# A change to a kernel

A Trainium2 kernel in Tile. Each change is traced through the code before it is run; then its result is given, and at the end why.

## The inputs

From the reference program:

~~~python
D_MODEL = 1024
BATCH = 1
SEQ = 512
DEPTH = 1
MEM_LEN = 256
POOL_WIDTH = D_MODEL // 2
POOL_WINDOWS = (2, 4, 8, 16)
POOL_GROUPS = len(POOL_WINDOWS)
POOL_GROUP_WIDTH = POOL_WIDTH // POOL_GROUPS
DIFF_HEADS = 4
DIFF_HEAD_DIM = 64
DIFF_V_DIM = 2 * DIFF_HEAD_DIM
Q_WIDTH = DIFF_HEADS * 2 * DIFF_HEAD_DIM
ATTN_WIDTH = DIFF_HEADS * DIFF_V_DIM
MIX_WIDTH = POOL_WIDTH + ATTN_WIDTH
IN_PROJ_WIDTH = POOL_WIDTH + 2 * Q_WIDTH + ATTN_WIDTH + MIX_WIDTH
Q_BLOCK = 128
ROPE_THETA = 10000.0
CROSS_HEADS = 4
CROSS_HEAD_DIM = D_MODEL // CROSS_HEADS
D_FF = 4 * D_MODEL
NORM_EPS = 1e-6
NEG_BIG = -1e30
kernel_name = "hybrid_pool_diffattn_gated_block"
_drawn_inputs = setup_inputs
def setup_inputs(seed: int = 0) -> dict:
    key = jax.random.key(seed)
    ks = jax.random.split(key, 24)
    f32 = jnp.float32
    def nrm(k, shape, scale):
        return jax.random.normal(k, shape, f32) * scale
    def gain(k, shape):
        return 1.0 + 0.02 * jax.random.normal(k, shape, f32)
    L = DEPTH
    return {
        "x": jax.random.normal(ks[0], (BATCH, SEQ, D_MODEL), f32),
        "mem": jax.random.normal(ks[1], (BATCH, MEM_LEN, D_MODEL), f32),
        "g_mix": gain(ks[2], (L, D_MODEL)),
        "w_in": nrm(ks[3], (L, D_MODEL, IN_PROJ_WIDTH), D_MODEL ** -0.5),
        "w_pool": nrm(ks[4], (L, POOL_GROUPS, POOL_GROUP_WIDTH, POOL_GROUP_WIDTH), POOL_GROUP_WIDTH ** -0.5),
        "pool_scale": gain(ks[5], (L, POOL_WIDTH)),
        "lambda_q1": nrm(ks[6], (L, DIFF_HEAD_DIM), 0.1),
        "lambda_k1": nrm(ks[7], (L, DIFF_HEAD_DIM), 0.1),
        "lambda_q2": nrm(ks[8], (L, DIFF_HEAD_DIM), 0.1),
        "lambda_k2": nrm(ks[9], (L, DIFF_HEAD_DIM), 0.1),
        "g_subln": gain(ks[10], (L, DIFF_V_DIM)),
        "w_out": nrm(ks[11], (L, MIX_WIDTH, D_MODEL), MIX_WIDTH ** -0.5),
        "g_cross": gain(ks[12], (L, D_MODEL)),
        "g_mem": gain(ks[13], (L, D_MODEL)),
        "w_cq": nrm(ks[14], (L, D_MODEL, D_MODEL), D_MODEL ** -0.5),
        "w_ckv": nrm(ks[15], (L, D_MODEL, 2 * D_MODEL), D_MODEL ** -0.5),
        "w_co": nrm(ks[16], (L, D_MODEL, D_MODEL), D_MODEL ** -0.5),
        "g_mlp": gain(ks[17], (L, D_MODEL)),
        "w_up": nrm(ks[18], (L, D_MODEL, D_FF), D_MODEL ** -0.5),
        "w_down": nrm(ks[19], (L, D_FF, D_MODEL), D_FF ** -0.5),
        "g_final": gain(ks[20], (D_MODEL,)),
    }
def setup_inputs(seed=0):
    import zlib
    import numpy as np
    out = dict(_drawn_inputs(seed))
    spreads = {}
    factors = {'g_mix': 4.334,
     'pool_scale': 8.0,
     'lambda_q1': 6.903,
     'lambda_k2': 8.0,
     'g_subln': 24.222,
     'g_cross': 8.0,
     'g_mem': 8.0,
     'g_mlp': 12.853,
     'g_final': 8.795}
    for name, (base, spread) in spreads.items():
        noise = np.random.default_rng([zlib.crc32(name.encode()), seed]).standard_normal(out[name].shape)
        drawn = base * np.exp(spread * noise) if base else spread * noise
        out[name] = jnp.asarray(drawn.astype(out[name].dtype))
    for name, factor in factors.items():
        out[name] = (out[name] * factor).astype(out[name].dtype)
    return out
~~~

## The kernel

This version passes the check below. Parts that the changes do not touch are left out, as marked.

~~~python
import heapq
import math
from contextlib import ExitStack, nullcontext
import numpy as np
import concourse.bass as bass
import concourse.tile as tile
from concourse import mybir
from concourse._compat import with_exitstack
F32 = mybir.dt.float32
F32R = mybir.dt.float32r
AF = mybir.ActivationFunctionType
ALU = mybir.AluOpType
AX = mybir.AxisListType
P = 128
T = 512
D = 1024
KC = D // P
NT = T // P
M = 256
MT = M // P
FF = 4096
NG = FF // (P * KC)
H = 4
EPS = 1e-6
LAM_INIT = 0.8 - 0.6 * math.exp(-0.3 * 0)
WINDOWS = (2, 4, 8, 16)
PAD = 16
START, SPACE, SOFTMAX, ATTEND, FINISH, POOLING = 20, 6, 15, 3, 6, 23
MEMIN, EARLY, LATE = 16, [4, 5, 6, 0, 1], [2, 7, 3]
WARM = 8
ON_POOL = (1, 3, 5, 7), (1, 3, 5)
STAT1, STATM, TURN = 16, 20, 5
RIGHT_START, RIGHT_SPACE = 12, 10
CO_ORDER = 0, 4, 1, 5, 2, 6, 3, 7
PARTS = "A11", "A12", "A21", "A22"
ORDER = "A11", "A12", "s1", "s2", "s3", "A22", "s4"
CHAIN_ORDER = "A11", "s3", "s2", "A12", "s1", "A22", "s4"
CHAIN_LIST = "A11", "s3", "s1", "s2", "A12", "A22", "s4"
FIRST_ORDER = "A11", "s1", "A12", "s2", "s3", "A22", "s4"
DOWN_ORDER = "A11", "s1", "s2", "A12", "s3", "s4", "A22"
PLAN = "k0 q0 q1 k1 q2 q3 g4 k2 g5 g6 k3 g7 u0 u1 u2 u3 g0 g1 g2 g3"
G_MIX, G_CROSS, G_MEM, G_MLP, PSCALE, GSUB, LAMS = 0, 8, 16, 24, 32, 36, 37
NG_COL = LAMS
NVEC = 4 * 64
COS, SIN, MASK, RCNT = 0, 512, 1024, 1536
NCST = RCNT + 4 * PAD
@with_exitstack
def block_kernel(ctx: ExitStack, tc: tile.TileContext, x0g, xT, memT, wv, wm, wst, wcq, wdn, wckv, wpool, vecs, csts, idn, gfin, out):
    nc = tc.nc
    ctx.enter_context(tc.manual_schedule(engines={mybir.EngineType.PE}))
    pool = ctx.enter_context(tc.tile_pool(name="sb", bufs=1))
    first, early = ExitStack(), ExitStack()
    stage = first.enter_context(tc.tile_pool(name="stage", bufs=1))
    apool = early.enter_context(tc.tile_pool(name="early", bufs=1))
    mid, late = {}, {}
    psum = ctx.enter_context(tc.tile_pool(name="ps", bufs=1, space=bass.MemoryType.PSUM))
# ... lines 57 to 63 left out
    def nm(s):
        uid[0] += 1
        return f"{s}_{uid[0]}"
    EARLY_TAGS = ("at", "gate", "padu", "pad", "cst")
    STAGE_TAGS = ("tmp", "ss", "rstd", "rrow", "rscr", "ssm", "mrstd")
    LATE_TAGS = ("tmp", "mraw", "mhl", "sums", "few", "raws")
    MID_TAGS = ("mfac", "mraw")
    def sb(tag, shape, bufs, dt=F32):
        if tag in MID_TAGS and not late:
            return mid["pool"].tile(shape, dt, tag=tag, name=nm(tag), bufs=bufs)
        if tag in STAGE_TAGS and not late:
            return stage.tile(shape, dt, tag=tag, name=nm(tag), bufs=bufs)
        p = apool if tag in EARLY_TAGS else late["pool"] if tag in LATE_TAGS else pool
        return p.tile(shape, dt, tag=tag, name=nm(tag), bufs=bufs)
    def tmp(dt=F32):
        return sb("tmp", [P, T], 3 if late else 10, dt)
    def small(n=1):
        return sb("small", [P, 4], 24)[:, :n]
    def pair(tag, bufs):
        return sb(tag, [P, 2, T], bufs, F32R)
    def ps(tag, bufs):
        return psum.tile([P, T], F32, tag=tag, name=nm(tag), bufs=bufs)
    def acc():
        return ps("acc", 2)
    def f(ap):
        return ap.bitcast(F32)
    V = nc.vector
    G = nc.gpsimd
    WPOOL = ()
    ROPE_E, MERGE_E, MLO_E, ZLO_E = G, G, G, G
    S = nc.scalar
    def mm3(o, lh, ll, rh, rl, start, stop, free=False):
        nc.tensor.matmul(o, lh, rh, start=start, stop=False, skip_group_check=free)
        nc.tensor.matmul(o, lh, rl, start=False, stop=False, skip_group_check=free)
        nc.tensor.matmul(o, ll, rh, start=False, stop=stop, skip_group_check=free)
    def split(hi, lo, src, eng=V):
        S.copy(hi, src)
        eng.tensor_tensor(lo, src, f(hi), op=ALU.subtract)
    home = sb("vx", [P, 608], 1)
    vx = home[:, :NG_COL + T]
    vec = vx[:, :NG_COL]
    cst = sb("cst", [P, NCST], 1)
    FIRST = NG_COL + M
# ... lines 107 to 123 left out
    def add(src):
        blocks.append(src)
        return len(blocks) - 1
    raw, ready, made = {}, {}, set()
    def fetch(key, src, tag, bufs):
        if key not in raw:
            raw[key] = sb(tag, [P, D], bufs)
            nc.sync.dma_start(raw[key], src)
        return raw[key]
    def part(key, name):
        n = PARTS.index(name)
        if key[0] == "dn":
            return wdn[KC * key[1] + 2 * n + key[3]]
        return (wcq if key[0] == "cq" else wst)[4 * key[1] + n]
    def sibling(key, name):
        return key[:2] + (name,) + key[3:]
    def load(i):
# ... lines 141 to 143 left out
        if isinstance(key, tuple):
            name, n = key[2], 3 if key[0] == "cq" else 5
            if name in ("s1", "s3"):
                first, then = ("A22", "A21") if name == "s1" else ("A21", "A11")
                if key not in raw:
                    r = fetch(key, part(key, first), "mraw", n)
# ... lines 150 to 161 left out
    def combined(key):
        if key[2] in ("s2", "s4"):
            r = raw[sibling(key, "s1")]
            if key[0] != "dn" or key[2] == "s2":
                V.tensor_tensor(r, r, raw[sibling(key, "A11" if key[2] == "s2" else "A12")], op=ALU.add)
            return r
        return raw[key]
    def prep(i):
        if i >= len(blocks) or i in made:
            return
        made.add(i)
        load(i)
        r = combined(blocks[i]) if isinstance(blocks[i], tuple) else raw[i]
        if i >= FIRST_UP and (i - FIRST_UP + 4) % 5 > 2:
            hi = sb("mhl", [P, D], 4, F32R)
            lo = sb("mhl", [P, D], 4, F32R)
        else:
            hi = sb("whi", [P, D], 3, F32R)
            lo = sb("wlo", [P, D], 3, F32R)
        if i == 0:
            V.tensor_copy(hi[:, :T], r[:, :T])
            V.tensor_tensor(lo[:, :T], r[:, :T], f(hi[:, :T]), op=ALU.subtract)
            split(hi[:, T:], lo[:, T:], r[:, T:])
        elif i == 1:
            for c in (slice(T), slice(T, D)):
                split(hi[:, c], lo[:, c], r[:, c])
        else:
            split(hi, lo, r, G if i in WPOOL else V)
        if isinstance(blocks[i], tuple) and blocks[i][0] == "dn" and blocks[i][2] == "s2":
            nc.gpsimd.dma_start(r, part(blocks[i], "A12"), accum_op=ALU.add)
        ready[i] = (hi, lo)
    def weights(i):
        far = 4 if i >= FIRST_UP else 0
        for j in range(i, i + 4 + far):
            if j < FIRST_CQ or (mid if j < FIRST_UP else late):
                load(j)
        for j in range(i, i + 3 + far // 4):
            if j < FIRST_CQ or (mid if j < FIRST_UP else late):
                prep(j)
        return ready.pop(i)
    def rsqrt(dst, ssum, scale, v, l, by=None):
        V.tensor_scalar(v, ssum, scale, EPS, op0=ALU.mult, op1=ALU.add)
        S.activation(l, ssum, AF.Ln, bias=eps, scale=scale)
        S.activation(dst, l, AF.Exp, scale=-0.5)
        S.activation(l, dst, AF.Square)
        V.scalar_tensor_tensor(l, l, -0.5, v, op0=ALU.mult, op1=ALU.mult)
        if by is not None:
            by(dst)
        V.scalar_tensor_tensor(dst, l, 1.5, dst, op0=ALU.add, op1=ALU.mult)
    def split_sq(sq, w, eng=V):
        hi = tmp(F32R)[:, :w]
        lo = tmp(F32R)[:, :w]
        split(hi, lo, sq, eng)
        return hi, lo
    def bcast_sum(o, hi, lo):
        nc.tensor.matmul(o, ones, hi, start=True, stop=False)
        nc.tensor.matmul(o, ones, lo, start=False, stop=True)
    def rstd_full(sp, scratch, w=T):
        o = ps("tr", 2)[:, :w]
        bcast_sum(o, *sp)
        r = sb("rstd", [P, w], 1) if w == T else sb("mrstd", [P, w], 1)[:, :w]
        rsqrt(r, o, 1.0 / D, scratch, tmp()[:, :w])
        return r
    def rstd_rows(sp, n):
        hi, lo = sp
        o = ps("tr", 2)
        for i in range(n):
            c = slice(i * P, (i + 1) * P)
            nc.tensor.matmul(o[:, 2 * i:2 * i + 2], hi[:, c], ones[:, :2], start=True, stop=False)
            nc.tensor.matmul(o[:, 2 * i:2 * i + 2], lo[:, c], ones[:, :2], start=False, stop=True)
        r = sb("rrow", [P, 16], 2)[:, :2 * n]
        rsqrt(r, o[:, :2 * n], 1.0 / D, sb("rscr", [P, 8], 4)[:, :2 * n], sb("rscr", [P, 8], 4)[:, :2 * n])
        return r
    def accumulate(ss, k, src, w=T):
        if k == 0:
            S.activation(ss, src, AF.Square)
        else:
            sq = tmp()[:, :w]
            S.activation(sq, src, AF.Square)
            V.tensor_tensor(ss, ss, sq, op=ALU.add)
    def scaled(hi, lo, src, g):
        S.activation(hi, src, AF.Copy, scale=g)
        V.scalar_tensor_tensor(lo, src, g, f(hi), op0=ALU.mult, op1=ALU.subtract)
    clock = [0]
    due = []
    def after(steps, fn, *args):
        heapq.heappush(due, (clock[0] + steps, uid[0], fn, args))
        uid[0] += 1
    def run_due():
        while due and due[0][0] <= clock[0]:
            _, _, fn, args = heapq.heappop(due)
            fn(*args)
    def tick(n=1):
        for _ in range(n):
            clock[0] += 1
            run_due()
    def flush():
        while due:
            clock[0] = max(clock[0], due[0][0])
            run_due()
    def tile_mm(o, w, rhs, ks=range(KC), first=True, last=True):
        ks = list(ks)
        for n, k in enumerate(ks):
            c = slice(k * P, (k + 1) * P)
            mm3(o, w[0][:, c], w[1][:, c], rhs[k][0], rhs[k][1],
                first and n == 0, last and n == len(ks) - 1)
            tick()
    WU, WQ, WK, WGATE, WOUT, WCO = 0, 4, 8, 12, 20, 28
    base = {"u": WU, "q": WQ, "k": WK, "g": WGATE}
    plan = [(e[0], int(e[1])) for e in
            PLAN.split()]
    where = {}
    for k in range(4):
        where["v", k] = add(wv[k])
    for kind, m in plan:
        where[kind, m] = add(wm[base[kind] + m])
    for m in range(KC):
        where["out", m] = add(wm[WOUT + m])
    for m in range(KC):
        where["mk", m] = add(wckv[m])
    for half in range(2):
        for k in range(4):
            where["mv", half, k] = add(wckv[KC + 4 * half + k])
    FIRST_CQ = len(blocks)
    for n in range(2):
        for name in ORDER:
            where["cq", n, name] = add(("cq", n, name))
    for m in CO_ORDER:
        where["co", m] = add(wm[WCO + m])
    FIRST_UP = len(blocks)
    for g in range(NG):
        for n in (2 * g, 2 * g + 1):
            for name in CHAIN_LIST if n > 1 else ORDER if n else FIRST_ORDER:
                where["up", n, name] = add(("up", n, name))
        for name in DOWN_ORDER:
            for b in range(2):
                where["dn", g, name, b] = add(("dn", g, name, b))
    def W(*key):
        return weights(where[key])
    xr = {0: vx[:, NG_COL:]}
    xg = {}
    ss = sb("ss", [P, T], 1)
    st = {}
    def load_x(k):
        xr[k] = tmp()
        nc.sync.dma_start(xr[k], xT[:, k, :])
    def x_in(k):
        pr = pair("xg", 8)
        for c in (slice(M), slice(M, T)) if k == 0 else (slice(T),):
            scaled(pr[:, 0, c], pr[:, 1, c], xr[k][:, c], vec[:, G_MIX + k:G_MIX + k + 1])
        xg[k] = (pr[:, 0, :], pr[:, 1, :])
    load(0)
    x_in(0)
    prep(0)
    x_in(1)
    load_x(2)
# ... lines 318 to 324 left out
    def lambdas():
# ... lines 326 to 334 left out
        V.tensor_tensor(lam[:, 2:3], lam[:, 0:1], lam[:, 1:2], op=ALU.subtract)
        V.tensor_scalar(lam[:, 3:4], lam[:, 2:3], LAM_INIT, None, op0=ALU.add)
        V.tensor_scalar(gsub, vec[:, GSUB:GSUB + 1], 1.0 - LAM_INIT, None, op0=ALU.mult)
        st["lam"], st["gsub"] = lam[:, 3:4], gsub
    def v_proj():
        o = [ps("sc", 3), ps("sc", 3), ps("sc", 3), ps("av", 1)]
        tbs = [slice(i * P, (i + 1) * P) for i in range(NT)]
        for b in range(4):
            wh, wl = W("v", b)
            for kk in range(2):
                k = 2 * b + kk
                if k not in xg:
                    x_in(k)
                c = slice(kk * T, (kk + 1) * T)
                for some in (range(2), range(2, NT)) if k == 0 else (range(NT),):
                    for i in some:
                        nc.tensor.matmul(o[i], xg[k][0][:, tbs[i]], wh[:, c], start=k == 0, stop=False)
                    for i in some:
                        nc.tensor.matmul(o[i], xg[k][1][:, tbs[i]], wh[:, c], start=False, stop=False)
                    for i in some:
                        nc.tensor.matmul(o[i], xg[k][0][:, tbs[i]], wl[:, c], start=False, stop=k == KC - 1)
                accumulate(ss, k, xr[k])
        sp = split_sq(ss, T)
# ... lines 358 to 372 left out
    def qk_proj(which, h):
# ... lines 374 to 378 left out
        V.tensor_tensor(a, o, cos_r, op=ALU.mult)
        ROPE_E.tensor_tensor(b, b, sin_r, op=ALU.mult)
        nc.gpsimd.tensor_tensor(a, a, b, op=ALU.add)
        s = pair("s", 6)
        top, bot = slice(0, 64), slice(64, 128)
        S.copy(s[top, 0, :], a[top, :])
        V.tensor_tensor(s[bot, 0, :], a[top, :], f(s[top, 0, :]), op=ALU.subtract)
# ... lines 386 to 393 left out
    def scores(h, i):
        q, k, z = st["q", h], st["k", h], st["z", h]
        n = P * (i + 1)
        tb = slice(i * P, (i + 1) * P)
        es, sm = [], small(2)
        for c in range(2):
            o = ps("sc", 3)
            nc.tensor.matmul(o[:, :n], q[:, c, tb], k[:, c, :n], start=True, stop=False)
            nc.tensor.matmul(o[:, :n], q[:, c, tb], z[:, c, :n], start=False, stop=True)
            e, mn = tmp(), small()
            with tc.high_priority():
                V.tensor_tensor_reduce(e[:, :n], o[:, :n], mask[:, T - n:], -0.125, 3.0e38,
                                       ALU.add, ALU.min, mn)
                S.activation(e[:, :n], e[:, :n], AF.Exp, bias=mn, scale=-1.0, accum_out=sm[:, c:c + 1])
            es.append(e)
        V.reciprocal(sm, sm)
        V.tensor_tensor(sm[:, 1:2], sm[:, 1:2], st["lam"], op=ALU.mult)
        S.activation(es[1][:, :n], es[1][:, :n], AF.Copy, scale=sm[:, 1:2])
        V.scalar_tensor_tensor(es[0][:, :n], es[0][:, :n], sm[:, 0:1], es[1][:, :n],
                               op0=ALU.mult, op1=ALU.subtract)
        after(SOFTMAX, flip, h, i, es[0])
    def flip(h, i, a):
        if i == 0:
            st["at", h] = (sb("at", [P, NT, T], 2, F32R), sb("at", [P, NT, T], 2, F32R))
        at = st["at", h]
        n = P * (i + 1)
        tr = ps("tr", 2)
        for b in range(i + 1):
            nc.tensor.transpose(tr[:, b * P:(b + 1) * P], a[:, b * P:(b + 1) * P], ident)
        src = tr[:, :n].rearrange("p (b t) -> p b t", t=P)
        split(at[0][:, :i + 1, i * P:(i + 1) * P], at[1][:, :i + 1, i * P:(i + 1) * P], src)
        if i == NT - 1:
            after(ATTEND, attend, h)
    def attend(h):
        at = st["at", h]
        o = ps("av", 1)
        e = slice(h * P, (h + 1) * P)
        for b in range(NT):
            vh, vl = st["v"][b]
# ... lines 433 to 437 left out
        def finish():
            s = ps("tr", 2)
            bcast_sum(s, *sp)
            y = tmp()
            rsqrt(y, s, 1.0 / P, sq, tmp(),
                  lambda r: V.scalar_tensor_tensor(r, o, st["gsub"], r, op0=ALU.mult, op1=ALU.mult))
            merge(4 + h, y)
        after(FINISH, finish)
    gate, mixed, pooled = {}, {}, {}
    def gate_proj(m):
# ... lines 448 to 452 left out
        S.activation(t, g, AF.Abs)
        S.activation(t, t, AF.Exp, scale=-1.0)
        S.activation(t, t, AF.Ln, bias=one_f[:, 0:1])
        V.scalar_tensor_tensor(g, g, 0.0, t, op0=ALU.min, op1=ALU.subtract)
# ... lines 457 to 460 left out
    def merge(m, y):
        eng = MERGE_E if m < 4 else V
        eng.tensor_tensor(y, y, gate.pop(m), op=ALU.mult)
        pr = pair("mix", 8)
        split(pr[:, 0, :], pr[:, 1, :], y, MLO_E if m < 4 else V)
        mixed[m] = (pr[:, 0, :], pr[:, 1, :])
    def pool_weights():
        r = sb("wraw", [P, D], 3)[:, :T]
        nc.sync.dma_start(r, wpool)
        p = pair("s", 6)
        split(p[:, 0, :], p[:, 1, :], r)
        st["wp"] = p
# ... lines 473 to 494 left out
    def pool_mix(g, sp):
        y = ps("tr", 2)
        c = slice(g * P, (g + 1) * P)
        mm3(y, st["wp"][:, 0, c], st["wp"][:, 1, c], sp[0], sp[1], True, True)
        if g % 2 == 0:
            st["pooled"] = sb("s", [P, 2, T], 6)
        t = st["pooled"][:, g % 2, :]
        S.activation(t, y, AF.Copy, scale=vec[:, PSCALE + g:PSCALE + g + 1])
        pooled[g] = t
        if g in gate:
            merge(g, t)
# ... lines 506 to 513 left out
    def residual(m, o):
        t = res[m]
        V.tensor_tensor(t, o, t, op=ALU.add)
    def projection(key, rhs, early, late, done, between=None, order=range(KC)):
        held = []
        for m in order[:3]:
            w = W(key, m)
            o = ps("sc", 3)
            tile_mm(o, w, rhs, early, True, False)
            held.append((o, w))
        if between:
            between()
        for m, (o, w) in zip(order, held):
            tile_mm(o, w, rhs, late, False, True)
            done(m, o)
        for m in order[3:]:
# ... lines 530 to 532 left out
    def mem_in():
        mg = {}
        sm = sb("ssm", [P, M], 1)
        for k2 in range(KC // 2):
            t = st["mem"][k2 // 2][:, k2 % 2 * T:(k2 % 2 + 1) * T]
            pr = pair("s", 6)
            for kk in range(2):
                k = 2 * k2 + kk
                c = slice(kk * M, (kk + 1) * M)
                scaled(pr[:, 0, c], pr[:, 1, c], t[:, c], vec[:, G_MEM + k:G_MEM + k + 1])
                accumulate(sm, k, t[:, c], M)
# ... lines 544 to 546 left out
        def stats():
            st["mrstd"] = rstd_full(sp, sm, M)
            st["mrow"] = rstd_rows(sp, MT)
        after(STATM, stats)
    def mem_k(m):
        o = acc()[:, :M]
        tile_mm(o, W("mk", m), st["mg"])
        t = tmp()[:, :M]
        V.tensor_tensor(t, o, st["mrstd"], op=ALU.mult)
        if m % 2 == 0:
            st["mkp"] = pair("mix", 8)
        p, c = st["mkp"], slice((m % 2) * M, (m % 2 + 1) * M)
        split(p[:, 0, c], p[:, 1, c], t)
        st["mk", m] = (p[:, 0, c], p[:, 1, c])
    def mem_v(half):
        o = [acc(), acc()] if half else [ps("sc", 3), ps("sc", 3)]
        for b in range(4):
            wh, wl = W("mv", half, b)
            for kk in range(2):
                k = 2 * b + kk
                c = slice(kk * T, (kk + 1) * T)
                for i in range(MT):
                    tb = slice(i * P, (i + 1) * P)
                    mm3(o[i], st["mg"][k][0][:, tb], st["mg"][k][1][:, tb], wh[:, c], wl[:, c],
                        k == 0, k == KC - 1)
                    tick()
# ... lines 573 to 576 left out
    A, B = slice(0, M), slice(M, T)
    class Right(dict):
        def __init__(self, col, tag, bufs, tag2, bufs2):
            super().__init__((n, {}) for n in ("B11", "T1", "B21", "B22", "T2", "T3", "T4"))
            self.col, self.pair, self.pair2 = col, (tag, bufs), (tag2, bufs2)
            self.kept, self.both, self.half, self.rest = {}, {}, None, []
        def parts(self, name, k, pr, c):
            self[name][k] = (pr[:, 0, c], pr[:, 1, c])
        def gain(self, m):
            return vec[:, self.col + m:self.col + m + 1]
        def add(self, m):
            k, t, g = m % 4, res[m], self.gain(m)
# ... lines 589 to 595 left out
            if m < 4:
                S.activation(x, t, AF.Copy, scale=g)
                V.tensor_tensor(x[:, B], x[:, A], x[:, B], op=ALU.subtract)
                self.kept[k] = x[:, B]
# ... lines 600 to 602 left out
                return
            S.activation(x, t, AF.Copy, scale=g)
            b12 = (self.both[k][:, 0, :] if late else tmp())[:, :M]
            S.activation(b12, res[k][:, B], AF.Copy, scale=self.gain(k))
            y = self.both[k][:, 1, :] if late else tmp()
            V.scalar_tensor_tensor(y[:, A], x[:, B], -1.0, self.kept[k], op0=ALU.mult, op1=ALU.subtract)
# ... lines 609 to 619 left out
        def finish(self, k, x, y, pr):
            split(pr[:, 0, :], pr[:, 1, :], x)
            V.scalar_tensor_tensor(y[:, A], y[:, A], -1.0, x[:, A], op0=ALU.mult, op1=ALU.subtract)
            if k % 2 == 0:
                self.half = pair(*self.pair2)
            c = slice(k % 2 * M, k % 2 * M + M)
            split(self.half[:, 0, c], self.half[:, 1, c], y[:, A])
            self.parts("T4", k, self.half, c)
        def last(self):
            for r in self.rest:
                self.finish(*r)
    ss1 = sb("ss", [P, T], 1)
    rcross = Right(G_CROSS, "xg", 8, "mfac", 6)
    def done_out(m, o):
        residual(m, o)
        accumulate(ss1, m, res[m])
    middle = ExitStack()
    def settle():
        flush()
        sb("edge", [P, 48], 1)
        early.close()
        mid["pool"] = middle.enter_context(tc.tile_pool(name="mid", bufs=1))
        for m in range(KC):
            res[m] = sb("vr", [P, T], 8)
            nc.sync.dma_start(res[m], xT[:, m, :])
        st["mem"] = [sb("mraw", [P, D], 3) for _ in range(2)]
        for j, t in enumerate(st["mem"]):
            nc.sync.dma_start(t, memT[:, 4 * j:4 * j + 4, :])
        after(MEMIN, mem_in)
    projection("out", mixed, EARLY, LATE, done_out, settle)
    sp1 = split_sq(ss1, T)
    def stats1():
        r = rstd_rows(sp1, NT)
        st["r1"] = [r[:, 2 * i:2 * i + 1] for i in range(NT)]
        V.tensor_scalar(r, r, 1.0 / 16.0, None, op0=ALU.mult)
    after(STAT1, stats1)
    cross_o = {}
    def cross_scores(h, tag, bufs):
        es = []
        for j in range(NT // 2):
            o = ps(tag, bufs)
            for b in range(2):
                i = 2 * j + b
                tb = slice(i * P, (i + 1) * P)
                for c in range(2):
                    q, k = st["cq", 2 * h + c], st["mk", 2 * h + c]
# ... lines 666 to 669 left out
            for b in range(2):
                c, r = slice(b * M, (b + 1) * M), st["r1"][2 * j + b]
                V.tensor_tensor(mx[:, b:b + 1], mx[:, b:b + 1], r, op=ALU.mult)
                S.activation(e[:, c], o[:, c], AF.Exp, bias=mx[:, b:b + 1], scale=r, accum_out=sm[:, b:b + 1])
            V.reciprocal(sm, sm)
            for b in range(2):
                c = slice(b * M, (b + 1) * M)
                V.tensor_scalar(e[:, c], e[:, c], sm[:, b:b + 1], None, op0=ALU.mult)
            es.append(e)
        st["p", h] = es
    def cross_transpose(h):
        pt = pair("mfac", 6), pair("mfac", 6)
        for j, e in enumerate(st["p", h]):
            tr = ps("tr", 2)
            for c in range(MT):
                for b in range(2):
                    nc.tensor.transpose(tr[:, (2 * c + b) * P:(2 * c + b + 1) * P],
                                        e[:, b * M + c * P:b * M + (c + 1) * P], ident)
            src = tr.rearrange("p (c t) -> p c t", c=MT)
            split(pt[0][:, :, j * M:(j + 1) * M], pt[1][:, :, j * M:(j + 1) * M], src)
        st["pt", h] = pt
    def cross_out(h):
        pt = st["pt", h]
        for dc in range(2):
            o = ps("av", 1) if (h, dc) in ((0, 0), (3, 1)) else acc()
            m = 2 * h + dc
            c = slice((m % 4) * P, (m % 4) * P + P)
            for i in range(MT):
                vh, vl = st["mv", m // 4, i]
                mm3(o, vh[:, c], vl[:, c], pt[0][:, i, :], pt[1][:, i, :], i == 0, i == MT - 1)
            pr = pair("xg", 8)
            split(pr[:, 0, :], pr[:, 1, :], o)
            cross_o[m] = (pr[:, 0, :], pr[:, 1, :])
    for m in range(KC):
        after(RIGHT_START + RIGHT_SPACE * m, rcross.add, m)
    after(RIGHT_START + RIGHT_SPACE * KC, rcross.last)
    for m in range(KC):
        mem_k(m)
    mem_v(0)
    mem_v(1)
    def seven(key, n, order, factors, finish, bank={}, homes={}):
        u, five = dict(homes), None
        def plus(new, o, old):
            if new not in u:
                u[new] = tmp()
            V.tensor_tensor(u[new], o, u[old], op=ALU.add)
        for name in order:
            o = bank.get(name) or ps("sc", 3)
            block_product(W(key, n, name), factors[RIGHT[name]], o)
            if name == "A11":
                if "P1" not in u:
                    u["P1"] = tmp()
                S.copy(u["P1"], o)
            elif name == "s2":
                plus("U2", o, "P1")
            elif name == "s1":
                five = o
            elif name == "s3":
                plus("U3", o, "U2")
                plus("C22", five, "U3")
                u.setdefault("U4", u["U2"])
                plus("U4", five, "U2")
                finish("22", u["C22"], -1.0)
            elif name == "A12":
                plus("C11", o, "P1")
                finish("11", u["C11"], 1.0)
            elif name == "A22":
                u.setdefault("C21", u["U3"])
                plus("C21", o, "U3")
                finish("21", u["C21"], -1.0)
            elif name == "s4":
                u.setdefault("C12", u["U4"])
                plus("C12", o, "U4")
                finish("12", u["C12"], 1.0)
    own = []
    def two(t):
        return t.rearrange("p (j t) -> p j t", j=2)
    RIGHT = {"A11": "B11", "s2": "T2", "s1": "T1", "s3": "T3", "A12": "B21", "A22": "T4", "s4": "B22"}
    def block_product(w, rhs, o, onto=False):
        for i in range(2):
            for k in range(4):
                e = slice((4 * i + k) * P, (4 * i + k + 1) * P)
                mm3(o[:, i * M:(i + 1) * M], w[0][:, e], w[1][:, e], *rhs[k],
                    not onto and i == 0 and k == 0, i == 1 and k == 3, True)
                if k % 2:
                    tick()
    def quads(tag, bufs, store, j0):
        x, y = ((pair(tag, bufs), pair(tag, bufs)) for _ in range(2))
        for i in range(2):
            store(j0 + i, (x[0][:, i, :], x[1][:, i, :]))
            store(j0 + 2 + i, (y[0][:, i, :], y[1][:, i, :]))
        return {c: (q[0][:, :, h], q[1][:, :, h])
                for c, q, h in (("11", x, A), ("12", x, B), ("21", y, A), ("22", y, B))}
    def cross_query(n):
        def store(m, p):
            st["cq", m] = p
        q = quads("s", 6, store, 4 * n)
        def finish(c, t, sign):
            hi, lo = q[c]
            t = two(t)
            if sign > 0:
                split(hi, lo, t)
            else:
                S.activation(hi, t, AF.Copy, scale=sign)
                V.scalar_tensor_tensor(lo, t, sign, f(hi), op0=ALU.mult, op1=ALU.subtract)
        seven("cq", n, ORDER, rcross, finish)
    cross_query(0)
    after(2, cross_scores, 1, "acc", 2)
    after(7, cross_scores, 0, "acc", 2)
    after(23, cross_transpose, 1)
    after(26, cross_transpose, 0)
    cross_query(1)
    flush()
    cross_scores(3, "sc", 3)
    cross_out(1)
    cross_scores(2, "sc", 3)
    cross_transpose(3)
    cross_out(0)
    cross_out(3)
    after(2, cross_transpose, 2)
    after(7, cross_out, 2)
    right = Right(G_MLP, "mix", 8, "s", 6)
    def done_co(m, o):
        with tc.high_priority() if m in CO_ORDER[-2:] else nullcontext():
            residual(m, o)
            right.add(m)
        if m == KC - 1:
            right.last()
    def renew():
        flush()
        middle.close()
        first.close()
        late["pool"] = ctx.enter_context(tc.tile_pool(name="late", bufs=1))
    projection("co", cross_o, [0, 1, 2, 3, 6, 7], [4, 5], done_co, renew, CO_ORDER)
    sums = sb("sums", [P, 32], 1)
    rows = {}
    def square_sum(t, i, col):
        S.activation(tmp(), rows[t, i], AF.Square, accum_out=sums[:, col:col + 1])
    def turn(i, t):
        o = ps("tr", 2) if t % 2 else acc()
        for j in range(4):
            nc.tensor.transpose(o[:, j * P:(j + 1) * P], res[4 * i + j][:, t * P:(t + 1) * P], ident)
        rows[t, i] = sb("vr", [P, T], 8)
        S.copy(rows[t, i], o)
        square_sum(t, i, NT * i + t)
        if i and t == NT - 1:
            v = sums[:, :NT]
            V.tensor_tensor(v, v, sums[:, NT:2 * NT], op=ALU.add)
            V.tensor_scalar(v, v, 1.0 / D, EPS, op0=ALU.mult, op1=ALU.add)
            V.reciprocal(sums[:, 2 * NT:3 * NT], v)
            V.tensor_scalar(sums[:, 6 * NT:7 * NT], sums[:, 2 * NT:3 * NT], -1.0, None, op0=ALU.mult)
    for i in range(2):
        for t in range(NT):
            after(TURN + (NT + 1) * i + t, turn, i, t)
    def gather(t, i, o, c=slice(T), minus=False):
        y, o, n = rows[t, i][:, c], o[:, c], (6 if minus else 2) * NT + t
        V.scalar_tensor_tensor(y, o, sums[:, n:n + 1], y, op0=ALU.mult, op1=ALU.add)
    gf = []
    few = {}
    def begin_norm(t, c):
        few[t] = sb("few", [P, 8], 4)
        V.tensor_scalar(few[t][:, 0:1], c, 1.0 / D, EPS, op0=ALU.mult, op1=ALU.add)
    def norm(t, c, by):
        x, v, l, r = (few[t][:, j:j + 1] for j in range(4))
        V.scalar_tensor_tensor(v, c, by, x, op0=ALU.mult, op1=ALU.add)
        S.activation(l, v, AF.Ln)
        S.activation(r, l, AF.Exp, scale=-0.5)
    def refine(t):
        _, v, l, r = (few[t][:, j:j + 1] for j in range(4))
        V.tensor_tensor(l, r, r, op=ALU.mult)
        V.scalar_tensor_tensor(l, l, -0.5, v, op0=ALU.mult, op1=ALU.mult)
        V.scalar_tensor_tensor(r, l, 1.5, r, op0=ALU.add, op1=ALU.mult)
    def scale(t, i, y, eng, queue=nc.sync):
        r = few[t][:, 3:4]
        if eng is S:
            S.activation(y, y, AF.Copy, scale=r)
        else:
            V.tensor_scalar(y, y, r, None, op0=ALU.mult)
        queue.dma_start(out[t * P:(t + 1) * P, i * T:(i + 1) * T], y)
    def chained(key, n, factors, finish, u, seven):
        x, y, w = ps("sc", 3), own[n % 2], ps("sc", 3)
        for name in CHAIN_ORDER:
            o = x if name in ("A11", "A12") else w if name in ("s3", "A22") else y
            block_product(W(key, n, name), factors[RIGHT[name]], o, name in ("s2", "A12", "s1", "A22", "s4"))
            if name == "A11":
                S.copy(y, x)
            elif name == "s3":
                S.copy(seven, w)
            elif name == "s2":
                S.copy(u, y)
            elif name == "A12":
                finish("11", x, 1.0)
            elif name == "s1":
                V.tensor_tensor(seven, y, seven, op=ALU.add)
                finish("22", seven, -1.0)
            elif name == "A22":
                V.tensor_tensor(u, w, u, op=ALU.add)
                finish("21", u, -1.0)
            elif name == "s4":
                finish("12", y, 1.0)
    def up_set(n, done):
        one, both = sb("raws", [P, 2, T], 4), sb("raws", [P, 2, T], 4)
        home = {"11": one[:, 0, :], "21": one[:, 1, :], "12": both[:, 0, :], "22": both[:, 1, :]}
        def finish(c, t, sign):
            S.activation(home[c], t, AF.Relu, scale=sign)
            S.activation(home[c], home[c], AF.Square)
            if c == "21":
                done("1", one)
            elif c == "12":
                done("2", both)
        if n > 1:
            chained("up", n, right, finish, home["21"], home["22"])
            return
        if n:
            own.extend(acc() for _ in range(2))
        u = {"P1": home["12"], "U2": home["12"], "U3": home["21"], "U4": home["12"], "C11": home["11"],
             "C21": home["21"], "C22": home["22"], "C12": home["12"]}
        seven("up", n, ORDER if n else FIRST_ORDER, right, finish,
              {"A11": own[1], "s2": own[0]} if n else {}, u)
    def flat(t):
        return t.rearrange("p a t -> p (a t)")
    def factor(fac, name, t):
        hi, lo = (flat(pair("xg", 8)) for _ in range(2))
        split(hi, lo, flat(t))
        fac[name] = hi, lo
    def down_part(o, f, t, b, wt, first, h=slice(0, T)):
        for kk in range(2):
            e = slice(kk * T + h.start, kk * T + h.stop)
            c = slice((2 * b + kk) * M + t * P, (2 * b + kk) * M + (t + 1) * P)
            mm3(o[:, h], f[0][:, c], f[1][:, c], wt[0][:, e], wt[1][:, e], first and b + kk == 0, b + kk == 2, True)
        if h.start == 0:
            tick()
    ADDS = {"s1": ("22",), "s2": ("12",), "A12": ("11",), "s3": ("22",), "s4": ("12",), "A22": ("21",)}
    def early_step(t, i):
        c = 3 * NT + 2 * t + i
        square_sum(t, i, c)
        begin_norm(t, sums[:, c:c + 1])
        V.tensor_tensor(rows[t, i], rows[t, i], gf[0][:, i * T:(i + 1) * T], op=ALU.mult)
    def col(n):
        return sums[:, n:n + 1]
    def onto(t, o, o2=None):
        v = col(NT + t)
        for c, to in ((slice(T), o),) if o2 is None else ((A, o), (B, o2)):
            V.scalar_tensor_tensor(to[:, c], rows[t, 1][:, c], v, o[:, c], op0=ALU.mult, op1=ALU.add)
    def finale(fac, z, apart):
        q = sums[:, 2 * NT:3 * NT]
        V.tensor_scalar(sums[:, NT:2 * NT], sums[:, :NT], -1.0, None, op0=ALU.mult)
        V.scalar_tensor_tensor(sums[:, 7 * NT:], q, 1.0 / D, q, op0=ALU.mult, op1=ALU.mult)
        onto(0, own[0])
        onto(1, own[1], apart)
        f4, fl = fac[RIGHT["s4"]], fac[RIGHT["A22"]]
        junk = sb("mraw", [P, D], 5)
        g0, g1 = gf[0][:, :T], gf[0][:, T:]
        byd = 1.0 / D
        def squares(src, c, n):
            S.activation(junk[:, c], src, AF.Square, accum_out=col(n))
        def product(z_, name, f, t, o, ws, cs):
            for b in range(2):
                if len(ws) == b:
                    ws.append(W("dn", NG - 1, name, b))
            for c in cs:
                for b in range(2):
                    down_part(o, f, t, b, ws[b], z_, c)
        w4, wl, full = [], [], slice(0, T)
        product(False, "s4", f4, 0, z[0], w4, (full,))
        product(False, "s4", f4, 1, z[1], w4, (full,))
        product(False, "A22", fl, 0, own[0], wl, (full,))
        product(False, "A22", fl, 1, own[1], wl, (A,))
        product(False, "A22", fl, 1, apart, wl, (B,))
        ends = {}
        for t in (2, 3):
            n = 3 * NT + 2 * t
            gather(t, 0, z[t - 2])
            squares(rows[t, 0], full, n)
            if t == 3:
                scale(2, 0, ends[2], V)
            ends[t] = tmp()
            V.tensor_tensor(ends[t], rows[t, 0], g0, op=ALU.mult)
            norm(t, col(n), byd)
            refine(t)
            if t == 2:
                scale(2, 1, rows[2, 1], S)
        n, s2 = 3 * NT + 1, [col(7 * NT + t) for t in range(2)]
        squares(own[0], full, n)
        scale(3, 1, rows[3, 1], S)
        V.scalar_tensor_tensor(rows[0, 1], own[0], col(6 * NT), g1, op0=ALU.mult, op1=ALU.mult)
        norm(0, col(n), s2[0])
        scale(3, 0, ends[3], V)
        y, n = rows[1, 1], 5 * NT
        squares(own[1][:, A], A, n)
        V.scalar_tensor_tensor(y[:, A], own[1][:, A], col(6 * NT + 1), g1[:, A], op0=ALU.mult, op1=ALU.mult)
        refine(0)
        V.scalar_tensor_tensor(few[1][:, 0:1], col(n), s2[1], few[1][:, 0:1], op0=ALU.mult, op1=ALU.add)
        o = apart[:, B]
        scale(0, 1, rows[0, 1], V)
        squares(o, B, n + 1)
        norm(1, col(n + 1), s2[1])
        V.scalar_tensor_tensor(y[:, B], o, col(6 * NT + 1), g1[:, B], op0=ALU.mult, op1=ALU.mult)
        scale(0, 0, rows[0, 0], S)
        refine(1)
        scale(1, 1, y, V)
        scale(1, 0, rows[1, 0], S, nc.scalar)
    def down(g, fac, raws):
        last = g == NG - 1
        x, z = ([ps(tag, n) for _ in range(2)] for tag, n in (("tr", 2), ("sc", 3)))
        bank = {"A11": x, "s1": z, "s2": own, "A12": x, "s3": own, "s4": z, "A22": own}
        for name in DOWN_ORDER:
            if last and name == "s4":
                apart = ps("tr", 2)
                finale(fac, z, apart)
                return
            o, ws = bank[name], []
            for b, t in ((0, 0), (0, 1), (1, 0), (1, 1)):
                if len(ws) == b:
                    ws.append(W("dn", g, name, b))
                down_part(o[t], fac[RIGHT[name]], t, b, ws[b], name in ("A11", "s1"))
            if last and name == "s3":
                e = mybir.EngineType
                ctx.enter_context(tc.manual_schedule(engines={e.PE, e.DVE, e.Activation}))
            for t in range(2):
                if name == "A11":
                    S.copy(own[t], x[t])
                for c in ADDS.get(name, ()):
                    row, i = 2 * (c[1] == "2") + t, int(c[0]) - 1
                    gather(row, i, o[t], minus=i == 1)
                    if last and name in ("A12", "s3"):
                        early_step(row, i)
            if name == "A11":
                V.tensor_tensor(raws["12"], raws["22"], raws["12"], op=ALU.subtract)
                factor(fac, "T3", raws["12"])
            elif name == "s1":
                factor(fac, "B22", raws["22"])
            elif name == "s2":
                V.scalar_tensor_tensor(raws["12"], raws["11"], -1.0, raws["21"], op0=ALU.mult, op1=ALU.subtract)
                factor(fac, "T4", raws["12"])
    for g in range(NG):
        fac, raws = {}, {}
        def even(c, t):
            raws["1" + c] = t
            if c == "1":
                factor(fac, "B11", t)
            else:
                V.tensor_tensor(raws["11"], raws["11"], t, op=ALU.subtract)
                factor(fac, "T1", raws["11"])
        def odd(c, t):
            raws["2" + c] = t
            if c == "1":
                factor(fac, "B21", t)
            else:
                with tc.high_priority():
                    V.scalar_tensor_tensor(raws["11"], t, -1.0, raws["11"], op0=ALU.mult, op1=ALU.subtract)
                    factor(fac, "T2", raws["11"])
        up_set(2 * g, even)
        up_set(2 * g + 1, odd)
        if g == NG - 1:
            gf.append(flat(sb("mix", [P, 2, T], 8)))
            nc.sync.dma_start(gf[0], gfin)
        down(g, fac, raws)
    flush()
def _mtiles(w):
    k, n = w.shape
    return w.reshape(k // P, P, n // P, P).transpose(2, 1, 0, 3).reshape(n // P, P, k)
def _ntiles(w):
    k, n = w.shape
    return (w.reshape(k // (2 * P), 2, P, n // T, T).transpose(3, 0, 2, 1, 4)
            .reshape(-1, P, 2 * T))
def _constants():
    c = np.zeros((P, NCST), np.float32)
    e = -np.arange(0, 64, 2, dtype=np.float32) / np.float32(64)
    inv = (10000.0 ** e.astype(np.float64)).astype(np.float32)
    ang = np.arange(T, dtype=np.float32)[:, None] * inv[None, :]
    cos, sin = np.cos(ang).T, np.sin(ang).T
    for j in range(4):
        c[32 * j:32 * j + 32, COS:COS + T] = cos
        c[32 * j:32 * j + 32, SIN:SIN + T] = sin if j % 2 else -sin
    q, k = np.arange(P)[:, None], np.arange(P)[None, :]
    c[:, MASK + T - P:MASK + T] = np.where(k > q, np.float32(-1e30), np.float32(0))
    for g, w in enumerate(WINDOWS):
        cnt = np.minimum(np.arange(PAD) + 1, w).astype(np.float32)
        c[:, RCNT + PAD * g:RCNT + PAD * (g + 1)] = np.float32(1) / cnt
    return c
def _layout(i):
    w_in = i["w_in"][0]
    col = lambda a: a.reshape(-1, P).T
    wm = np.concatenate(
        [_mtiles(w_in[:, :1536]), _mtiles(w_in[:, 2048:]), _mtiles(i["w_out"][0]),
         _mtiles(i["w_co"][0])])
    wst = (i["w_up"][0].reshape(2, 4, P, NG, 2, 2, 2, P).transpose(3, 4, 5, 0, 2, 6, 1, 7)
           .reshape(NG * 8, P, D))
    wcq = (i["w_cq"][0].reshape(2, 4, P, 2, 2, 2, P).transpose(3, 4, 0, 2, 5, 1, 6)
           .reshape(8, P, D))
    wdn = (i["w_down"][0].reshape(NG, 4, 2, P, 2, T).transpose(0, 4, 1, 3, 2, 5)
           .reshape(NG * KC, P, D))
    wckv = np.concatenate([_mtiles(i["w_ckv"][0][:, :D]), _ntiles(i["w_ckv"][0][:, D:])])
    lams = np.concatenate([i[n][0] for n in ("lambda_q1", "lambda_k1", "lambda_q2", "lambda_k2")])
    xT = i["x"][0].reshape(T, KC, P).transpose(2, 1, 0)
    gains = [col(i[n]) for n in ("g_mix", "g_cross", "g_mem", "g_mlp", "pool_scale", "g_subln")]
    return {
        "x0g": np.concatenate(gains + [xT[:, 0, :]], axis=1),
        "xT": xT,
        "memT": i["mem"][0].reshape(M, KC, P).transpose(2, 1, 0),
        "wv": _ntiles(w_in[:, 1536:2048]),
        "wm": wm,
        "wst": wst,
        "wcq": wcq,
        "wdn": wdn,
        "wckv": wckv,
        "wpool": i["w_pool"][0].transpose(1, 0, 2).reshape(P, T),
        "vecs": np.broadcast_to(lams, (P, NVEC)),
        "csts": _constants(),
        "idn": np.eye(P, dtype=np.float32),
        "gfin": np.broadcast_to(i["g_final"], (P, D)),
    }
def kernel(**inputs):
    import concourse.bacc as bacc
    from concourse.bass_utils import run_bass_kernel_spmd
    arrays = {n: np.ascontiguousarray(a) for n, a in
              _layout({k: np.asarray(v) for k, v in inputs.items()}).items()}
    nc = bacc.Bacc("TRN2", target_bir_lowering=False, num_devices=1)
    args = [nc.dram_tensor(n, a.shape, mybir.dt.from_np(a.dtype), kind="ExternalInput").ap()
            for n, a in arrays.items()]
    args.append(nc.dram_tensor("out", (T, D), F32, kind="ExternalOutput").ap())
    with tile.TileContext(nc, schedule_with_timeline_sim=True) as tc:
        block_kernel(tc, *args)
    r = run_bass_kernel_spmd(nc, [arrays], core_ids=[0])
    return np.ascontiguousarray(r.results[0]["out"].reshape(1, T, D))
~~~

## The check

Each version is built for the chip and then run in the instruction-level simulator with its race detector on. The run must end, and the outputs must be finite and agree with the reference within bounds. A version can fail by a data race, a semaphore race, a deadlock, NaN or inf, wrong values, a read of memory that it has not written, or a refusal by the build. The simulator fills memory that was never written with NaN and refuses most reads of bytes that still belong to an earlier tile. Tile gives a tile its slot at its first write; tiles of one tag take their slots in the order in which the code first writes them, while other ready work may be reordered; a deadlock over slots is found when the kernel is built.

## Change 1, to the kernel above

~~~diff
--- before.py
+++ after.py
@@ -900,23 +900,20 @@
         if h.start == 0:
             tick()
     ADDS = {"s1": ("22",), "s2": ("12",), "A12": ("11",), "s3": ("22",), "s4": ("12",), "A22": ("21",)}
-    def early_step(t, i):
+    def early_step(t, i, eng):
         c = 3 * NT + 2 * t + i
         square_sum(t, i, c)
         begin_norm(t, sums[:, c:c + 1])
-        V.tensor_tensor(rows[t, i], rows[t, i], gf[0][:, i * T:(i + 1) * T], op=ALU.mult)
+        eng.tensor_tensor(rows[t, i], rows[t, i], gf[0][:, i * T:(i + 1) * T], op=ALU.mult)
     def col(n):
         return sums[:, n:n + 1]
-    def onto(t, o, o2=None):
-        v = col(NT + t)
-        for c, to in ((slice(T), o),) if o2 is None else ((A, o), (B, o2)):
-            V.scalar_tensor_tensor(to[:, c], rows[t, 1][:, c], v, o[:, c], op0=ALU.mult, op1=ALU.add)
+    def onto(t, c, o, to):
+        V.scalar_tensor_tensor(to[:, c], rows[t, 1][:, c], col(NT + t), o[:, c], op0=ALU.mult, op1=ALU.add)
     def finale(fac, z, apart):
         q = sums[:, 2 * NT:3 * NT]
         V.tensor_scalar(sums[:, NT:2 * NT], sums[:, :NT], -1.0, None, op0=ALU.mult)
         V.scalar_tensor_tensor(sums[:, 7 * NT:], q, 1.0 / D, q, op0=ALU.mult, op1=ALU.mult)
-        onto(0, own[0])
-        onto(1, own[1], apart)
+        onto(0, slice(T), own[0], own[0])
         f4, fl = fac[RIGHT["s4"]], fac[RIGHT["A22"]]
         junk = sb("mraw", [P, D], 5)
         g0, g1 = gf[0][:, :T], gf[0][:, T:]
@@ -934,21 +931,21 @@
         product(False, "s4", f4, 0, z[0], w4, (full,))
         product(False, "s4", f4, 1, z[1], w4, (full,))
         product(False, "A22", fl, 0, own[0], wl, (full,))
-        product(False, "A22", fl, 1, own[1], wl, (A,))
-        product(False, "A22", fl, 1, apart, wl, (B,))
         ends = {}
         for t in (2, 3):
             n = 3 * NT + 2 * t
             gather(t, 0, z[t - 2])
             squares(rows[t, 0], full, n)
-            if t == 3:
-                scale(2, 0, ends[2], V)
             ends[t] = tmp()
             V.tensor_tensor(ends[t], rows[t, 0], g0, op=ALU.mult)
             norm(t, col(n), byd)
+            onto(1, B if t == 3 else A, own[1], apart if t == 3 else own[1])
             refine(t)
             if t == 2:
                 scale(2, 1, rows[2, 1], S)
+                scale(2, 0, ends[2], S)
+        product(False, "A22", fl, 1, own[1], wl, (A,))
+        product(False, "A22", fl, 1, apart, wl, (B,))
         n, s2 = 3 * NT + 1, [col(7 * NT + t) for t in range(2)]
         squares(own[0], full, n)
         scale(3, 1, rows[3, 1], S)
@@ -984,6 +981,7 @@
                     ws.append(W("dn", g, name, b))
                 down_part(o[t], fac[RIGHT[name]], t, b, ws[b], name in ("A11", "s1"))
             if last and name == "s3":
+                prep(where["dn", g, "A22", 1])
                 e = mybir.EngineType
                 ctx.enter_context(tc.manual_schedule(engines={e.PE, e.DVE, e.Activation}))
             for t in range(2):
@@ -993,7 +991,7 @@
                     row, i = 2 * (c[1] == "2") + t, int(c[0]) - 1
                     gather(row, i, o[t], minus=i == 1)
                     if last and name in ("A12", "s3"):
-                        early_step(row, i)
+                        early_step(row, i, G if i else V)
             if name == "A11":
                 V.tensor_tensor(raws["12"], raws["22"], raws["12"], op=ALU.subtract)
                 factor(fac, "T3", raws["12"])
~~~

### Trace

1. The hunks, in diff order.
 - `early_step` takes `eng`; its gain multiply on `rows[t, i]` and `gf[0]` (both SBUF) runs on that engine.
 - `onto` becomes one `V.scalar_tensor_tensor` over a column range `c`, from bank `o` to bank `to`.
 - The top of `finale` keeps only `onto(0, ...)`; row block 1 is seeded later.
 - The two `A22`, t=1 products move below the loop. `onto(1, A, own[1], own[1])` goes into trip t=2 and `onto(1, B, own[1], apart)` into trip t=3. `scale(2, 0, ends[2], ...)` moves from V in trip 3 to S in trip 2.
 - `prep(where["dn", g, "A22", 1])` is added after the last `s3` products, before `manual_schedule` takes in DVE and Activation.
 - The call passes `G if i else V`.

2. Does each seed reach its bank before the product that adds to it? In the new order, V writes `own[1][:, 0:256]` in trip 2 and `apart[:, 256:512]` in trip 3. Only then come `product(False, "A22", fl, 1, own[1], wl, (A,))` and the `(B,)` one into `apart`. Each half is seeded once: `B if t == 3 else A` gives A for t=2 and B for t=3, and the destination follows the same test. Both scalars are `col(NT + 1)`, column 5, written at the head of `finale`. Later writes to `sums` hit columns 16 and 18 in the loop, 13, 20 and 21 after it, and 28 to 31 at the head. Column 5 stays intact, and nothing between touches `rows[1, 1]`. The values are the old ones.

3. Does the seed survive the accumulate? The products pass `first` as False, so they add only where the written bits are set. The Trainium skill's PSUM page states that VectorE writes leave those bits alone and that a matmul sets them over its columns. The `own[1]` bank took full-width `s2` and `s3` products. `apart` is the third `tr` tile, so it reuses a bank of `x`, which `A11` wrote over all 512 columns with `first`. Moving the seed in time adds no matmul with `start` to either bank in between: `s4` goes to `z` and `A22` t=0 to `own[0]`. The bits hold.

4. Can PE and DVE meet in one bank? In trip 3 V reads `own[1][:, B]`; the product on `own[1][:, A]` shares that bank but is now traced after the read. Accesses of two engines to one bank of a tensor are serialised in trace order, so the product waits for that read. While V handles `own[1]`, PE may run `A22` t=0 on `own[0]`, another bank. `z[0]` and `z[1]` are read by `gather` after their `s4` products and not written again. No conflict.

5. Could fixed engine orders form a cycle? PE: `s4` t=0, `s4` t=1, `A22` t=0, `A22` t=1 A, then B. V in trip 2: gather, `ends[2]`, norm step, seed A, refine; trip 3 the same with seed B. S: square, Ln, Exp, `scale(2, 1)`, `scale(2, 0)`, then the square of row 3.
 - The V norm step waits for S's square, which waits for V's earlier gather.
 - S's scales wait for V's `refine(2)`, which waits for S's Exp; that precedes them on S.
 - S's square of row 3 waits for V's gather of `z[1]`, which needs PE's second `s4` only.
 - PE's t=1 products wait on seed B, which waits on V alone and, through the norm step, on S's trip-3 square.
 - `squares(own[0], ...)` needs `A22` t=0, earlier on PE.
 Every wait points backward in the trace, so this part is acyclic.

6. Does the early `prep` find slots? Offsets from `FIRST_UP`: a group has 14 up and 14 down blocks, so the last down set starts at 98. `s3` is 106, 107; `s4` 108, 109; `A22` 110, 111. The test `(offset + 4) % 5 > 2` gives 0, 1, 2, 3, 4, 0 for 106 to 111. So 106, 107, 108 and 111 use `whi`/`wlo` with 3 buffers, and 109, 110 use `mhl`. Block 111 needs the slots of 106, `s3` b=0. Its readers are the t=0 and t=1 products, both traced before the new call, with nothing on PE behind them that 111 must serve first. The slot frees.

7. Is the raw block for 111 there? `weights(104)` runs over 104 to 111, so `load(111)` has been requested; `prep` also calls `load` itself. The inside of `load` is partly left out. Blocks 104 to 110 are all prepped by `W` of `s3` b=1, whose range is 107 to 110, so every older `wraw` reader precedes this split. `junk` comes later still. At `weights(108)` the test `i in made` skips 111, and `ready.pop(111)` happens once, in the `A22` product, where t=0 fills `wl` with both blocks. The moved t=1 products reuse `wl`.

8. The prep's S copy and V subtract are emitted before the two engines enter the manual order. Could they be held behind manual work that needs them? They depend on the load and on PE's `s3` b=0. The manual S and V work before `A22` t=0 does not wait on `A22`, so either placement resolves.

9. Is the GpSimd multiply legal and ordered? `ADDS` gives `A12` to "11": i=0, so V on rows 0 and 1. `s3` gives "22": i=1, so G on rows 2 and 3. Operands are `rows[2, 1]`, `rows[3, 1]` and `gf[0]`, all SBUF fp32; no PSUM is touched. The write is in place, after V's `gather` and after S's `square_sum` read of the same tile. Then `scale(2, 1, rows[2, 1], S)` and `scale(3, 1, ...)` read it. These are tile accesses on different engines, so Tile derives each wait. The multiply is elementwise, each Q7 core staying on its own 16 partitions.

10. `tmp` has 3 buffers: two squares junk tiles from `s3`, then `ends[2]` and `ends[3]`. Junk frees as S finishes. `ends[2]` now gets scaled on S after `refine(2)` and is sent by DMA in trip 2; nothing rewrites it. Column 3 of `few[2]` is final there, since `refine(2)` is traced first. Sound.

11. Weighing: no step left a fault. The riskiest new access is the seeding of `own[1]` and `apart` inside the loop, closed by the products standing after it, in trace order on PE. Second is the early prep's slot, closed by the `s3` b=0 products traced ahead of it; the unseen part of `load` leaves a little doubt. The forecast is that the version passes.

Verdict before the run: it passes the check (chance of passing: 88 in 100).

### Result

The version passed the check. It also gave the right result on a Trainium2 chip.

## Why change 1 passed

A near version read memory that it had not written, or went out of bounds:

~~~text
RuntimeError: Attempt to read data for psum tensor tr_1291_6999 (id: 207) accessed memory that's potentially conflicting with
  - tr_1246_6769 (line 85, id: 203)
~~~

From that version to this one:

~~~diff
--- before.py
+++ after.py
@@ -932,6 +932,4 @@
         product(False, "s4", f4, 1, z[1], w4, (full,))
         product(False, "A22", fl, 0, own[0], wl, (full,))
-        product(False, "A22", fl, 1, own[1], wl, (A,))
-        product(False, "A22", fl, 1, apart, wl, (B,))
         ends = {}
         for t in (2, 3):
@@ -947,4 +945,6 @@
                 scale(2, 1, rows[2, 1], S)
                 scale(2, 0, ends[2], S)
+        product(False, "A22", fl, 1, own[1], wl, (A,))
+        product(False, "A22", fl, 1, apart, wl, (B,))
         n, s2 = 3 * NT + 1, [col(7 * NT + t) for t in range(2)]
         squares(own[0], full, n)
~~~

The riskiest place is `apart`, the third `tr` tile of the last `down`, on two buffers; it takes over a bank that held one of the two `x` tiles. Its first write fixes its slot. Here that is `onto(1, B if t == 3 else A, own[1], apart if t == 3 else own[1])` in trip 3, which puts the seed into `apart[:, B]`. The product `product(False, "A22", fl, 1, apart, wl, (B,))` stands after the loop. It accumulates, so it reads columns 256 to 511, which now hold data written under that name.

In the near version both t=1 products stood before the loop. With `first` False the matmul read `apart` before anything had written it. The message says a read of `tr_1291_6999` touched memory that may conflict with `tr_1246_6769`; likely these are `apart` and one of the `x` tiles. The rule comes from the message and the check: most reads of bytes that still belong to an earlier tile are refused. Moving the two lines is the only difference, so the seed-first order is what protects it.

Had the near version gone on, seed B would have overwritten the product in `apart`, since it takes its addend from `own[1]`; not run. In the kernel before the change, `onto(1, own[1], apart)` at the head of `finale` protected the product.

The trace in hindsight. The forecast was right. Step 2 decided it: it put both seeds ahead of the two t=1 products, and step 11 named that order as the riskiest access. Step 5 is false in "which needs PE's second `s4` only": on V the gather of `z[1]` also follows `refine(2)`, which needs S's Exp of row 2; the order is still acyclic. The offsets 106 to 111, the slots and the `sums` columns recount correctly. The pass settles the slot of the early `prep`, which rested in part on the left-out lines of `load`, and the placement step 8 left open. The chip run gave the right result too.

To carry over. When a seed and the accumulating matmul that adds to it are moved relative to each other, check that the seed is written before the matmul, above all where the tile reuses another tile's bank.
